# A change to a kernel

A Trainium2 kernel in raw Bass. Each change is traced through the code before it is run; then its result is given, and at the end why.

## The inputs

From the reference program:

~~~python
D_MODEL = 1024
BATCH = 1
SEQ = 256
DEPTH = 2
GROUP_WIDTH = D_MODEL // 4
HEAD_DIM = 64
N_FOX_HEADS = GROUP_WIDTH // HEAD_DIM
N_DIL_HEADS = GROUP_WIDTH // HEAD_DIM
N_DIFF_HEADS = GROUP_WIDTH // HEAD_DIM
DIFF_HALF = HEAD_DIM // 2
S5_CH = 16
S5_GROUPS = GROUP_WIDTH // S5_CH
S5_STATE = 64
BLOCK = 128
DIL_PAIRS = ((128, 1), (512, 4), (2048, 16))
REL_BUCKETS = 32
REL_MAX_EXACT = REL_BUCKETS // 2
REL_MAX_DIST = 2048
N_KEYS = 128
N_EXPERTS = N_KEYS * N_KEYS
PEER_HEADS = 8
PEER_TOPK = 16
PEER_QDIM = 256
PEER_CHUNK = 128
RMS_EPS = 1e-6
SPLIT_SIZES = [GROUP_WIDTH, GROUP_WIDTH, GROUP_WIDTH, N_FOX_HEADS,
               GROUP_WIDTH, GROUP_WIDTH, GROUP_WIDTH,
               GROUP_WIDTH, GROUP_WIDTH, GROUP_WIDTH,
               GROUP_WIDTH]
SPLIT_POINTS = [int(v) for v in np.cumsum(SPLIT_SIZES)[:-1]]
IN_WIDTH = int(sum(SPLIT_SIZES))
kernel_name = "hybrid_fox_dilated_diff_s5_peer"
~~~

The reference program's inputs, by name, type and shape:

~~~text
x: float32 [1, 256, 1024]
w_in: float32 [2, 1024, 2564]
b_forget: float32 [2, 4]
w_out: float32 [2, 1024, 1024]
norm_mix: float32 [2, 1024]
norm_ffn: float32 [2, 1024]
fox_q_norm: float32 [2, 64]
fox_k_norm: float32 [2, 64]
dil_q_norm: float32 [2, 64]
dil_k_norm: float32 [2, 64]
diff_q_norm: float32 [2, 32]
diff_k_norm: float32 [2, 32]
diff_lambda: float32 [2, 4, 32]
diff_out_norm: float32 [2, 64]
rel_bias: float32 [32, 8]
s5_a_re: float32 [2, 16, 64]
s5_a_im: float32 [2, 16, 64]
s5_log_dt: float32 [2, 16]
s5_b_re: float32 [2, 16, 64, 16]
s5_b_im: float32 [2, 16, 64, 16]
s5_c_re: float32 [2, 16, 16, 64]
s5_c_im: float32 [2, 16, 16, 64]
s5_d: float32 [2, 16, 16]
s5_glu_w: float32 [2, 256, 256]
s5_glu_b: float32 [2, 256]
peer_wq: float32 [2, 1024, 2048]
peer_keys: float32 [2, 8, 2, 128, 128]
peer_u: float32 [2, 16384, 1024]
peer_v: float32 [2, 16384, 1024]
~~~

## The kernel

This version passes the check below. Parts that the changes do not touch are left out, as marked.

~~~python
import math
from contextlib import ExitStack
import numpy as np
import concourse.bass as bass
from concourse import mybir
ALU = mybir.AluOpType
ACT = mybir.ActivationFunctionType
AX = mybir.AxisListType.X
F32 = mybir.dt.float32
U32 = mybir.dt.uint32
P = 128
D = 1024
SEQ = 256
NB = SEQ // P
DEPTH = 2
KC = D // P
GW = D // 4
HD = 64
NH = GW // HD
DH = HD // 2
S5_G, S5_C, S5_N = 16, 16, 64
NJ = S5_G * S5_N // P
BUCKETS, MAX_EXACT, MAX_DIST = 32, 16, 2048
NK = 128
NE = NK * NK
PH, TOPK = 8, 16
HP = 2 * PH
SLOTS = PH * TOPK
EPS = 1e-6
NEG = -1.0e30
RING_G = 4
HELD = 2 * RING_G
RING = 10
PASSES = DEPTH * NB
HALVES = SLOTS // RING_G
IN_SPLIT = [GW, GW, GW, NH, GW, GW, GW, GW, GW, GW, GW]
IN_ORDER = [7, 10, 8, 9, 1, 2, 0, 3, 5, 6, 4]
IN_W = sum(IN_SPLIT)
SU, FF = 3 * GW, 4 * GW
ZQ_W = FF + NH
KV_W = IN_W - ZQ_W
KEYS, VALS = 0, 3 * GW
BANK_CUTS = [0, 512, 1024, 1536, 1796, 2308, IN_W]
FIRST_CUTS = (0, 1024, 1796, IN_W)
WIN_SLOTS = 3
WIN_AT = 2560
GROUPS = (2, 2, 0, 1)
KEY_GROUPS = (2, 0, 1)
KEYS_DONE = (5, 8, 11)
OUT_CUTS = (0, 2, 4, 6, KC)
R_FQ, R_FK, R_DQ, R_DK = 0, 64, 128, 192
R_CQ, R_CK = 256, 288
R_CO = 320
R_BF = 384
R_LAM = 388
R_LC = 516
R_SD = 520
R_GB = 776
R_W = 1032
C_ID, C_GAIN = 0, 128
C_REST = C_GAIN + 2 * DEPTH * KC
C_TRI, C_ONE, C_MASK, C_TAU = C_REST, C_REST + 128, C_REST + 256, C_REST + 384
C_HM2, C_HM4, C_IOTA = C_REST + 512, C_REST + 514, C_REST + 518
C_FLIP = C_REST + 534
C_W = C_FLIP + 128
S_AR, S_AI, S_DT = 0, 8, 16
S_BR, S_BI = 24, 24 + NJ * S5_C
S_CR = S_BI + NJ * S5_C
S_CI = S_CR + GW
S_W = S_CI + GW
TWO_PI = 2.0 * math.pi
PI_A = 6.28125
PI_B = 0.0019340515136718750
PI_C = TWO_PI - PI_A - PI_B
ROUND = 12582912.0
def bc(ap, axis, n):
    dims = [list(d) for d in ap.ap]
    dims.insert(axis, [0, n])
    return bass.AP(ap.tensor, ap.offset, dims)
def rep(ap, n):
    return bass.AP(ap.tensor, ap.offset, [list(ap.ap[0]), [0, n]])
class Order:
    def __init__(self, eng, sem):
        self.eng, self.sem, self.n = eng, sem, 0
    def __call__(self, ins):
        ins.then_inc(self.sem, 1)
        self.n += 1
        self.eng.wait_ge(self.sem, self.n)
    def free(self, ins):
        ins.then_inc(self.sem, 1)
        self.n += 1
    def join(self):
        self.eng.wait_ge(self.sem, self.n)
def plan_steps():
    project = [[f"project {k}", f"project {k + 1}"] for k in range(0, KC, 2)]
    start = [["rows 0", "square 0"], ["mean 0", "project 0", "project 1"], ["project 2"], ["project 3", "project 4"],
             ["project 5"], ["row", "project 6", "project 7", "z"]]
    middle = [["s5 in", "lam", "qk sums"],
              ["bu", "qk scale 0"],
              ["keys 0", "turn back 0"],
              ["logits 0", "softmax 0", "turn back 1"],
              ["logits 2", "differ 0", "scan 0"],
              ["weights 0", "keys 1", "softmax 1", "scan 1"],
              ["heads 0", "logits 4", "differ 1", "qk scale 1"],
              ["weights 1", "logits 5", "softmax 2", "turn on 0"],
              ["keys 2", "weights 2", "heads 1", "inverse 2", "turn on 1"],
              ["heads 2", "logits 6", "co sums"],
              ["logits 7", "y 0", "softmax 3", "co scale"],
              ["weights 3", "y 1", "s5 out", "inverse 3"],
              ["heads 3", "gate rows"],
              ["glu", "mixed rows 0"],
              ["out 0", "gated"],
              ["mixed rows 1", "out 1"],
              ["out 2"],
              ["out 3"],
              ["rows 1", "square 1", "gain"],
              ["query 0", "mean 1"]]
    search = [["score 0", "query 1", "best 0"], ["score 1", "query 2", "best 1"], ["score 2", "query 3", "pairs 0"],
              ["score 3", "ids 0"], ["best 2"], ["best 3"]]
    spread = [["pairs 1"], [], ["ids 1"], [], ["pairs 2"], [], [], ["ids 2"], [], [], ["pairs 3"], [], [], ["ids 3"]]
    tail = [["pairs 1"], ["ids 1"], ["pairs 2"], ["ids 2"], ["pairs 3"], ["ids 3"]]
    mix = start + middle + search
    assert len(mix) <= HALVES
    plan = []
    def do(names, n):
        for name in names:
            word = name.rsplit(" ", 1)
            if word[-1].isdigit():
                plan.append((word[0], n, int(word[1])))
            else:
                plan.append((name, n, 0))
    first = [["steps 0", "rows 0", "lines", "square 0", "phases 0", "sines 0", "mean 0", "tables 0"],
             ["columns 0", "columns 1", "columns 2", "columns 3", "z 0"],
             ["columns 4", "s5 in", "qk sums 1", "turned 0", "row", "columns 5", "bu", "qk scale 2", "lam"],
             ["keys 0", "columns 6", "columns 7", "turn back 0", "z 1", "next square"],
             ["logits 0", "softmax 0", "next rows", "turn back 1"],
             ["logits 2", "differ 0", "qk sums 2", "next mean", "scan 0"],
             ["columns 8", "weights 0", "softmax 1", "qk scale 3", "scan 1"],
             ["columns 9", "heads 0", "columns 10", "keys 1", "columns 11", "differ 1", "z 2", "qk sums 3", "turn on 0"],
             ["weights 1", "logits 4", "logits 5", "next columns 0", "next columns 1", "qk scale 1", "softmax 2", "turn on 1"],
             ["keys 2", "next columns 2", "weights 2", "heads 1", "next columns 3", "inverse 2"],
             ["heads 2", "logits 6", "co sums"],
             ["logits 7", "y 0", "next columns 4", "softmax 3", "steps 1", "co scale", "phases 1", "angles 0"],
             ["weights 3", "y 1", "next columns 5", "s5 out", "inverse 3", "angles 1"],
             ["heads 3", "gate rows", "angles 2"],
             ["glu", "angles 3", "mixed rows 0"],
             ["out 0", "gated", "angles 4", "sines 1", "mixed rows 1", "out 1", "out 2", "tables 1", "out 3"],
             ["next columns 6", "rows 1", "next columns 7", "next z", "square 1", "gain", "query 4", "turned 1", "mean 1", "score 4"],
             ["quick 0", "best 4", "pairs 4", "query 5", "score 5", "query 1", "score 1", "ids 4", "query 2", "score 2", "best 5", "pairs 5",
              "query 3", "score 3"]]
    for names in first:
        do(names, 0)
    inner = [["ids 5", "best 1"], ["rows 0", "best 2"], ["best 3"],
             ["project 0", "project 1", "project 2", "pairs 1", "ids 1"],
             ["project 3", "project 4", "project 5", "pairs 2", "ids 2"],
             ["row", "project 6", "project 7", "pairs 3", "ids 3", "z"]]
    for n in range(PASSES):
        if n == 0:
            own = [[name for name in names if name.split()[0] in ("best", "pairs", "ids")] for names in inner]
            mixing = [[name for name in names if name.split()[0] not in ("best", "pairs", "ids")] for names in inner] + middle + search
        else:
            own = tail if n + 1 < PASSES else spread
            mixing = mix if n + 1 < PASSES else []
        assert len(mixing) <= HALVES
        for i in range(HALVES):
            if n == PASSES - 1 and i == 0:
                plan.append(("h out", n, 0))
            plan.append(("dots", n, i))
            plan.append(("weigh", n, i))
            if i == 0 and n:
                plan.append(("gathered", n - 1, 0))
            if i == 0:
                plan.append(("rows of v", n, i))
            if i < len(own):
                do(own[i], n)
            if i < len(mixing):
                do(mixing[i], n + 1)
            if i:
                plan.append(("rows of v", n, i))
    plan.append(("gathered", PASSES - 1, 0))
    return plan
def trunk(nc, x_in, w_in, w_out, row_in, gain_ffn, s5_in, glu_w, peer_wq, keys_t, table_uv,
          rel_bias, const_in, bucket_in, out):
    ctx = ExitStack()
    with ctx:
        def sb(name, shape, dt=F32):
            return ctx.enter_context(nc.sbuf_tensor(name, shape, dt))
        def sem(name):
            return ctx.enter_context(nc.semaphore(name))
        ring = sb("ring", [P, RING, 2 * D])
        W = sb("W", [P, 16384])
        x = sb("x", [P, NB, D])
        h = sb("h", [P, NB, D])
        hT = sb("hT", [P, KC, P])
        zkv = sb("zkv", [P, NB, KV_W])
        bias = sb("bias", [P, 2 * NH, SEQ])
        cst = sb("cst", [P, C_W])
        row = sb("row", [P, R_W])
        s5t = sb("s5t", [P, 3072])
        small = sb("small", [P, 416])
        mags = sb("mags", [P, DEPTH, NJ])
        ids = sb("ids", [P, NB, SLOTS], U32)
        gates = sb("gates", [P, NB, SLOTS])
        dots = sb("dots", [P, HELD])
        acts = sb("acts", [P, HELD])
        weights = sb("weights", [P, HELD])
        diag = sb("diag", [P, HELD, P])
        key_rows = sb("key_rows", [P, HP * NK])
        win = W[:, WIN_AT:WIN_AT + WIN_SLOTS * IN_W].rearrange("p (k n) -> p k n", n=IN_W)
        wout_halves = [W[:, c0:c0 + 4096].rearrange("p (k n) -> p k n", k=KC // 2) for c0 in (8192, 4096)]
        wq_first = W[:, 12288:16384].rearrange("p (k n) -> p k n", k=KC)
        wq_slots = [W[:, 2560 + 4096 * i:6656 + 4096 * i].rearrange("p (k n) -> p k n", k=KC) for i in range(2)]
        ring_u, ring_v = ring[:, :, 0:D], ring[:, :, D:2 * D]
        pool = ring[:, :, :].rearrange("p a d -> p (a d)")
        wq_early = pool[:, 16384:20480].rearrange("p (k n) -> p k n", k=KC)
        def wq_at(n, i):
            if i == 0:
                return wq_first
            return wq_early if n == 0 and i == 1 else wq_slots[i % 2]
        first_at = [t.rearrange("p (k n) -> p k n", k=KC) for t in (
            W[:, 8192:16384], pool[:, 0:KC * (FIRST_CUTS[2] - FIRST_CUTS[1])],
            pool[:, 8192:8192 + KC * (FIRST_CUTS[3] - FIRST_CUTS[2])])]
        T = W[:, 0:8192]
        ident, tri = cst[:, C_ID:C_ID + P], cst[:, C_TRI:C_TRI + P]
        triones = cst[:, C_TRI:C_TRI + 2 * P]
        flip = cst[:, C_FLIP:C_FLIP + P]
        ones, causal = cst[:, C_ONE:C_ONE + P], cst[:, C_MASK:C_MASK + P]
        hm2, hm4 = cst[:, C_HM2:C_HM2 + 2], cst[:, C_HM4:C_HM4 + 4]
        mixed = h
        def zq_of(n):
            return h[:, n % NB, :]
        def by(ap, n):
            return ap.rearrange("p (n k) -> p n k", k=n)
        cosT, sinT = by(s5t[:, 0:1024], P), by(s5t[:, 1024:2048], P)
        bT = by(s5t[:, 2048:2560], P)
        cR, cI = s5t[:, 2560:2816], s5t[:, 2816:3072]
        pbuf = by(T[:, 0:1024], SEQ)
        um = by(T[:, 0:1024], P)
        pT = by(T[:, 1024:2048], P)
        qm = T[:, 2048:3072]
        kT = T[:, 3072:3584].rearrange("p (i k) -> p i k", k=SEQ)
        ybuf, sbuf, gT = T[:, 3584:3840], T[:, 3840:4096], T[:, 1024:1280]
        s5a, s5b, s5c, s5d = [by(T[:, 4096 + 1024 * i:5120 + 1024 * i], P) for i in range(4)]
        sq = T[:, 4096:5632].rearrange("p (a n) -> p a n", a=2)
        sq_first = pool[:, 14336:14848].rearrange("p (a n) -> p a n", a=2)
        gain_f, gain_rows = T[0:1, 1024:2048], T[:, 1024:2048]
        co_sq, skip = T[:, 7168:7424], T[:, 7424:7680]
        v16, i16f, best = by(T[:, 0:256], TOPK), by(T[:, 256:512], TOPK), by(T[:, 512:640], TOPK)
        posf, idf = T[:, 640:768], [T[:, 768:896], T[:, 896:1024]]
        i16, pos = by(T[:, 1024:1280].bitcast(U32), TOPK), by(T[:, 1280:1408].bitcast(U32), TOPK)
        posd = T[:, 1408:1536].bitcast(U32)
        cand = by(T[:, 1536:2048], 2 * P)
        hit = T[:, 2048:2560].rearrange("p (n k a) -> p n k a", k=TOPK, a=TOPK)
        kts, z_f = by(key_rows[:, :], NK), small[:, 412:416]
        qts, sc2 = by(W[:, 10752:11776], P), by(W[:, 11776:12288], NK)
        next_hT = diag
        mix_rstd, ffn_rstd = [small[:, 8 + b:9 + b] for b in range(NB)], [small[:, 408 + b:409 + b] for b in range(NB)]
        def gain_cols(n, i):
            c0 = C_GAIN + (2 * (n // NB) + i) * KC
            return cst[:, c0:c0 + KC]
        ps = ctx.enter_context(nc.psum_tensor("ps", [P, 8, 512], F32))
        lines = nc.dram_tensor("lines", [2 * NH, 512], F32, kind="Internal").ap()
        s5_dram = nc.dram_tensor("s5_dram", [DEPTH - 1, P, 3072], F32, kind="Internal").ap()
        cst_in, x_load, x_load_1, line_in = sem("cst_in"), sem("x_load"), sem("x_load_1"), sem("line_in")
        bias_in, lines_out = sem("bias_in"), sem("lines_out")
        s5_in_done = [sem(f"s5_in_{n}") for n in range(DEPTH)]
        lines_ps, lines_copied = sem("lines_ps"), sem("lines_copied")
        s5_tabled, s5_out, out_stored = sem("s5_tabled"), sem("s5_out"), sem("out_stored")
        pair_in = [sem(f"pair_in{i}") for i in range(RING)]
        dots_done, gelu_done, weights_done, diag_ready, v_used = (
            sem("dots_done"), sem("gelu_done"), sem("weights_done"), sem("diag_ready"), sem("v_used"))
        x_done = sem("x_done")
        dve_step, act_step = sem("dve_step"), sem("act_step")
        win_in = [sem(f"win_in{k}") for k in range(WIN_SLOTS)]
        first_in = [sem(f"first_in{k}") for k in range(KC)]
        wq_in = [sem(f"wq_in{k}") for k in range(2)]
        wq_first_in, wq_early_in, wout_low_load = sem("wq_first_in"), sem("wq_early_in"), sem("wout_low_load")
        row_load, s5_load, glu_load, ffn_load, wout_load, keys_load = (
            sem("row_load"), sem("s5_load"), sem("glu_load"), sem("ffn_load"), sem("wout_load"),
            sem("keys_load"))
        sumsq, mean_inv, rstd, h_ready = sem("sumsq"), sem("mean_inv"), sem("rstd"), sem("h_ready")
        rows_ps, rows_dve, rows_act = sem("rows_ps"), sem("rows_dve"), sem("rows_act")
        next_ps, next_dve, next_act = sem("next_ps"), sem("next_dve"), sem("next_act")
        chunk_used, z_ps, z_dve, z_act = sem("chunk_used"), sem("z_ps"), sem("z_dve"), sem("z_act")
        s5_exp, s5_ang, s5_sin, s5_bx, s5_bt_ps = sem("s5_exp"), sem("s5_ang"), sem("s5_sin"), sem("s5_bx"), sem("s5_bt_ps")
        lam_sum, lam_exp = sem("lam_sum"), sem("lam_exp")
        qk_inv, qk_rstd, qk_ready = sem("qk_inv"), sem("qk_rstd"), sem("qk_ready")
        f_bias, f_ln, f_ready = sem("f_bias"), sem("f_ln"), sem("f_ready")
        keys_ps, keys_ready = sem("keys_ps"), sem("keys_ready")
        logit_ps, logit_max, p_exp, p_ready = sem("logit_ps"), sem("logit_max"), sem("p_exp"), sem("p_ready")
        pT_ps, pT_ready, o_ps, o_used = sem("pT_ps"), sem("pT_ready"), sem("o_ps"), sem("o_used")
        co_inv, co_rstd, co_ready = sem("co_inv"), sem("co_rstd"), sem("co_ready")
        uT_ps, um_ready, bu_ps, bu_used = sem("uT_ps"), sem("um_ready"), sem("bu_ps"), sem("bu_used")
        s5_state, y_ps, y_ready, g_ready = sem("s5_state"), sem("y_ps"), sem("y_ready"), sem("g_ready")
        gT_ps, gT_ready, glu_ps, glu_sum, glu_sig, mixed_ready = (
            sem("gT_ps"), sem("gT_ready"), sem("glu_ps"), sem("glu_sum"), sem("glu_sig"), sem("mixed_ready"))
        gain_ps, mT_ps, mT_dve, mT_act, wo_ps, x_ready = sem("gain_ps"), sem("mT_ps"), sem("mT_dve"), sem("mT_act"), sem("wo_ps"), sem("x_ready")
        head_q_ps, head_qT, head_sc, cst_rest = sem("head_q_ps"), sem("head_qT"), sem("head_sc"), sem("cst_rest")
        quick_ready = sem("quick_ready")
        qT_ps, qT_ready, sc_ps, sc_used = sem("qT_ps"), sem("qT_ready"), sem("sc_ps"), sem("sc_used")
        h_in_ps = sem("h_in_ps")
        best_sub, gate_exp, ids_ready, gates_ready = sem("best_sub"), sem("gate_exp"), sem("ids_ready"), sem("gates_ready")
        K_BANK, Q_BANK = (2, 6, 6), (3, 5, 7)
        def o_at(g):
            return ps[:, 3, 0:256] if g == 1 else ps[:, 7, 256:512]
        plan = plan_steps()
        def walk(steps):
            for name, n, i in plan:
                if name in steps:
                    steps[name](n, i)
        line = pool[0:BUCKETS + 2, 7168:7680]
        line_sb = pool[0:2 * NH, 7680:8192]
        tab = pool[0:BUCKETS + 2, 6656:6656 + 2 * NH]
        s5p = [T[:, 7168:7168 + S_W], pool[:, 15360:15360 + S_W]]
        angs = [by(T[:, 1024:2048], P), by(T[:, 2048:3072], P)]
        turn_counts = [by(T[:, 2048:3072], P), by(pool[:, 14336:15360], P)]
        bsc = [T[:, 6144:7168], pool[:, 10240:11264]]
        tables_at = [s5t[:, :], pool[:, 11264:14336]]
        def glu_at(n):
            c0 = 7168 if n == 0 else 2048
            return (T if n else pool)[:, c0:c0 + 2 * GW].rearrange("p (k n) -> p k n", k=2)
        def heads_of(i):
            return slice(i - 4, i - 3) if i >= 4 else slice(2 * i, 2 * i + 2)
        def searched(n, i):
            return {4: 1, 5: 2, 1: 3, 2: 4, 3: 5}[i] if n == 0 else 4 * n + i + 2
        def z_bank(n, bank):
            return (2, 3, 0, 1, 0, 1)[bank] if n == 0 or n == 1 and bank >= 4 else 2 + bank
        def norms(n, i):
            return {(0, 1): 2, (1, 0): 1}.get((n, i), 2 * n + i)
        def z_count(n, bank):
            return 6 * n + 1 + (bank + 2 * (n == 1)) % 6
        def z_counts(n, group):
            return (3 * n + 3, 4 * n + 4) if group is None else (3 * n + (1, 3, 3)[group], 4 * n + (1, 2, 4)[group])
        QK_HEADS = ((0, 16), (8, 16), (0, 4), (4, 8))
        def qk_count(n, i):
            return n + 3 if i == 0 else i
        block = ctx.enter_context(nc.Block())
        @block.sync
        def _(sp):
            x_rows = x_in.rearrange("(b p) d -> p b d", p=P)
            sp.dma_start(cst[:, 0:C_REST], const_in[:, 0:C_REST]).then_inc(cst_in, 16)
            sp.dma_start(x[:, 0, :], x_rows[:, 0, :]).then_inc(x_load, 16)
            sp.dma_start(line, bucket_in).then_inc(line_in, 16)
            sp.dma_start(tab, rel_bias).then_inc(line_in, 16)
            def load_columns(group, rows, k):
                c0, c1 = FIRST_CUTS[group:group + 2]
                src = w_in[0, :, c0:c1].rearrange("(k p) n -> p k n", p=P)
                sp.dma_start(first_at[group][:, rows, :], src[:, rows, :]).then_inc(first_in[k], 16)
            load_columns(0, slice(0, 2), 0)
            sp.dma_start(cst[:, C_REST:C_W], const_in[:, C_REST:C_W]).then_inc(cst_rest, 16)
            sp.dma_start(s5p[0], s5_in[0]).then_inc(s5_in_done[0], 16)
            for k in range(1, 4):
                load_columns(0, slice(2 * k, 2 * k + 2), k)
            load_columns(1, slice(0, 4), 4)
            sp.dma_start(row[:, :], row_in[0].partition_broadcast(P)).then_inc(row_load, 16)
            load_columns(1, slice(4, 8), 5)
            sp.dma_start(x[:, 1, :], x_rows[:, 1, :]).then_inc(x_load_1, 16)
            for k in range(2):
                load_columns(2, slice(4 * k, 4 * k + 4), 6 + k)
            sp.dma_start(s5p[1], s5_in[1]).then_inc(s5_in_done[1], 16)
            def load_chunk(n, k):
                slot = k % WIN_SLOTS
                w = FIRST_CUTS[2] if n == 1 else IN_W
                sp.dma_start(win[:, slot, 0:w], w_in[n // NB, k * P:(k + 1) * P, 0:w]).then_inc(win_in[slot], 16)
# ... lines 365 to 422 left out
        def _(a):
            step = Order(a, act_step)
            def state_steps(_, n):
                a.wait_ge(s5_in_done[n], 16)
                a.activation(small[:, 16:24], s5p[n][:, S_DT:S_DT + NJ], ACT.Exp).then_inc(s5_exp, 1)
            def phases(_, n):
                a.wait_ge(s5_ang, 2 * n + 1)
                a.activation(mags[:, n, :], small[:, 24:32], ACT.Exp).then_inc(s5_exp, 1)
            def lines_out(n, i):
                a.wait_ge(lines_ps, 1)
                a.activation(line_sb, ps[0:2 * NH, 0, :], ACT.Copy).then_inc(lines_copied, 1)
            def sines(_, n):
                sinT, cosT = by(tables_at[n][:, 1024:2048], P), by(tables_at[n][:, 0:1024], P)
                a.wait_ge(s5_ang, 2 * n + 2)
                a.activation(sinT, angs[n], ACT.Sin).then_inc(s5_sin, 1)
                a.activation(cosT, angs[n], ACT.Sin, scale=0.5).then_inc(s5_sin, 1)
            def turned(_, n):
                if n:
                    a.wait_ge(s5_bt_ps, n + 1)
                    a.activation(tables_at[n][:, 2048:2560], ps[:, 0, :], ACT.Copy).then_inc(s5_tabled, 1)
            def square(n, i):
                m, b = norms(n, i), n % NB
                if i == 0:
# ... lines 446 to 455 left out
                a.activation(T[:, 0:D] if i else h[:, b, :], x[:, b, :], ACT.Square, accum_out=small[:, 0:1]).then_inc(sumsq, 1)
            def mean(n, i):
                a.wait_ge(mean_inv, norms(n, i) + 1)
                a.activation((mix_rstd, ffn_rstd)[i][n % NB], small[:, 4:5], ACT.Sqrt).then_inc(rstd, 1)
            def next_square(n, i):
                square(n + 1, 0)
            def next_mean(n, i):
                mean(n + 1, 0)
            def next_rows(n, i):
                a.wait_ge(next_ps, 1)
                for k in range(4, KC):
                    a.activation(next_hT[:, k, :], ps[:, 1, (k - 4) * P:(k - 3) * P], ACT.Copy,
                                 scale=gain_cols(n, 0)[:, k:k + 1]).then_inc(next_act, 1)
            def next_z(n, i):
                z_out(n + 1, 2)
            def rows(n, i):
                m = 2 * n + i
                a.wait_ge(cst_in, 16)
                a.wait_ge(rows_ps, m + 1)
                for k in range(4, KC):
                    a.activation(hT[:, k, :], ps[:, 3 + 2 * i, (k - 4) * P:(k - 3) * P], ACT.Copy,
                                 scale=gain_cols(n, i)[:, k:k + 1]).then_inc(rows_act, 1)
            def layer_row(n, i):
                if n % NB == 0:
                    a.wait_ge(lam_sum, n // NB + 1)
                    a.activation(small[:, 42:44], small[:, 40:42], ACT.Exp).then_inc(lam_exp, 1)
            def z_out(n, i):
                b = n % NB
                a.wait_ge(rstd, norms(n, 0) + 1)
                kv = zkv[:, b, :].rearrange("p (s k) -> p s k", s=2)
                for bank, dst in ((1, kv[:, :, 512:768]), (2, kv[:, :, 0:256]), (4, kv[:, :, 256:512]), (5, zq_of(n)[:, 256:512])):
                    if n == 0 and bank // 2 != i or n == 1 and (bank >= 4) != (i == 2):
                        continue
                    a.wait_ge(z_ps, z_count(n, bank))
                    src = ps[:, z_bank(n, bank), 0:BANK_CUTS[bank + 1] - BANK_CUTS[bank]]
                    a.activation(dst, src if bank == 5 else by(src, 256), ACT.Copy, scale=mix_rstd[b]).then_inc(z_act, 1)
            def s5_inputs(n, i):
                a.wait_ge(uT_ps, n + 1)
                if n == 0:
                    a.wait_ge(cst_rest, 16)
                else:
                    a.wait_ge(ids_ready, searched(n - 1, 3))
                u2 = T[:, 0:1024].rearrange("p (h j t) -> p h j t", h=2, j=4)
                for j in range(4):
                    a.activation(u2[:, :, j, :], by(ps[:, 2, 0:256], P), ACT.Copy, scale=hm4[:, j:j + 1]).then_inc(um_ready, 1)
            def keys(n, g):
                b = n % NB
                nk = P * (b + 1)
                a.wait_ge(keys_ps, 3 * n + g + 1)
                a.wait_ge(logit_ps, 4 * n + (0, 2, 3)[g])
                tq = by(ps[:, Q_BANK[g], 0:256], P)
                hm, c = (hm2, 2) if g else (hm4, 4)
                q4 = qm[:, 0:256 * c].rearrange("p (i c t) -> p i c t", i=2, c=c)
                for j in range(c):
                    a.activation(q4[:, :, j, :], tq, ACT.Copy, scale=hm[:, j:j + 1]).then_inc(keys_ready, 1)
                a.activation(kT[:, :, 0:nk], ps[:, K_BANK[g], 0:2 * nk].rearrange("p (i k) -> p i k", k=nk), ACT.Copy)\
                    .then_inc(keys_ready, 1)
            def qk_sums(n, i):
                if i in (0, 2):
                    a.wait_ge(f_bias, n + 1)
                    step(a.activation(small[:, 56:60], small[:, 48:52], ACT.Abs))
                    step(a.activation(small[:, 56:60], small[:, 56:60], ACT.Exp, scale=-1.0))
                    a.activation(small[:, 64:68], small[:, 56:60], ACT.Ln, bias=1.0).then_inc(f_ln, 1)
                a.wait_ge(qk_inv, qk_count(n, i))
                h0, h1 = QK_HEADS[i]
                inv, rs = [small[:, c:c + 32].rearrange("p (a n) -> p a n", a=2)[:, :, h0:h1] for c in (96, 128)]
                a.activation(rs, inv, ACT.Sqrt).then_inc(qk_rstd, 1)
            def softmax(n, g):
                nk = P * (n % NB + 1)
                lg = ps[:, 2:4, :].rearrange("p c n -> p (c n)")
                a.wait_ge(logit_max, 4 * n + g + 1)
                if 4 * n + g:
                    a.wait_ge(pT_ps, 4 * n + g)
                    a.wait_ge(p_ready, 4 * n + g)
                for i in range(4):
                    a.activation(pbuf[:, i, 0:nk], lg[:, i * nk:(i + 1) * nk], ACT.Exp, bias=small[:, 72 + i:73 + i],
                                 accum_out=small[:, 80 + i:81 + i]).then_inc(p_exp, 1)
# ... lines 533 to 544 left out
            def co_sums(n, i):
                a.wait_ge(co_inv, n + 1)
                a.activation(small[:, 196:200], small[:, 192:196], ACT.Sqrt).then_inc(co_rstd, 1)
            def s5_output(n, i):
                a.wait_ge(y_ready, n + 1)
                a.activation(ybuf, ybuf, ACT.Gelu_apprx_tanh).then_inc(g_ready, 1)
            def gate_rows(n, i):
                a.wait_ge(gT_ps, n + 1)
                a.wait_ge(o_ps, 4 * n + 4)
                a.activation(gT, ps[:, 6, 0:256], ACT.Copy).then_inc(gT_ready, 1)
            def glu_out(n, i):
                a.wait_ge(glu_sum, n + 1)
                a.activation(sbuf, sbuf, ACT.Sigmoid).then_inc(glu_sig, 1)
            def mixed_rows(n, i):
                a.wait_ge(mT_ps, 2 * n + i + 1)
                k = 4 + 2 * i
                a.activation(hT[:, k:k + 2, :], by(ps[:, 5, i * 256:i * 256 + 256], P), ACT.Copy).then_inc(mT_act, 1)
            def query(n, i):
                if i == 4:
                    a.wait_ge(head_q_ps, 1)
                    a.activation(qts[:, 0:2, :], by(ps[:, 6, 0:256], P), ACT.Copy).then_inc(head_qT, 1)
                    return
                if i == 5:
                    a.wait_ge(qT_ps, 1)
                    a.activation(qts[:, 2:4, :], by(ps[:, 6, 256:512], P), ACT.Copy).then_inc(qT_ready, 1)
                    return
                a.wait_ge(qT_ps, 4 * n + i + 1)
                a.activation(qts[:, 4 * (i % 2):4 * (i % 2) + 4, :], by(ps[:, 6 + i % 2, :], P), ACT.Copy).then_inc(qT_ready, 1)
            def find_ids(n, i):
                heads = heads_of(i)
                part = gates[:, n % NB, TOPK * heads.start:TOPK * heads.stop]
                a.wait_ge(best_sub, searched(n, i))
                a.wait_ge(rstd, norms(n, 1) + 1)
                a.activation(part, part, ACT.Exp, scale=ffn_rstd[n % NB]).then_inc(gate_exp, 1)
            def h_out(n, i):
                a.wait_ge(h_ready, n + 1)
                a.wait_ge(qT_ready, 4 * n + 4)
                a.activation(ps[:, 6:8, :].rearrange("p c n -> p (c n)"), h[:, n % NB, :], ACT.Copy).then_inc(h_in_ps, 1)
            def take_dots(n, i):
                m, g = HALVES * n + i, i % 2
                if i == 0:
                    a.wait_ge(rstd, norms(n, 1) + 1)
                a.wait_ge(dots_done, RING_G * (m + 1))
                if m >= 2:
                    a.wait_ge(weights_done, m - 1)
                a.activation(acts[:, g * RING_G:(g + 1) * RING_G], dots[:, g * RING_G:(g + 1) * RING_G],
                             ACT.Gelu_apprx_tanh, scale=ffn_rstd[n % NB]).then_inc(gelu_done, 1)
            def weigh(n, i):
                m, g = HALVES * n + i, i % 2
                a.wait_ge(weights_done, m + 1)
                if m == 0:
                    a.wait_ge(z_ps, 8)
                if m >= 2:
                    a.wait_ge(v_used, RING_G * (m - 1))
                for s in range(g * RING_G, (g + 1) * RING_G):
                    a.activation(diag[:, s, :], ident, ACT.Copy, scale=weights[:, s:s + 1]).then_inc(diag_ready, 1)
            walk({"steps": state_steps, "phases": phases, "lines": lines_out, "sines": sines, "turned": turned, "square": square, "mean": mean, "rows": rows,
                  "next square": next_square, "next mean": next_mean, "next rows": next_rows, "next z": next_z,
                  "row": layer_row, "z": z_out, "s5 in": s5_inputs, "keys": keys, "qk sums": qk_sums, "softmax": softmax,
                  "weights": head_weights, "co sums": co_sums, "s5 out": s5_output, "gate rows": gate_rows, "glu": glu_out,
                  "mixed rows": mixed_rows, "query": query, "ids": find_ids, "h out": h_out, "dots": take_dots, "weigh": weigh})
        @block.vector
        def _(v):
            step = Order(v, dve_step)
            v.wait_ge(cst_in, 16)
            def reduce_angle(t, k):
                step(v.tensor_scalar(k, t, 1.0 / TWO_PI, ROUND, ALU.mult, ALU.add))
                step(v.tensor_scalar(k, k, ROUND, None, ALU.subtract))
                for part in (PI_A, PI_B, PI_C):
                    step(v.scalar_tensor_tensor(out=t, in0=k, scalar=-part, in1=t, op0=ALU.mult, op1=ALU.add))
            def phases(_, n):
                ar, ai = s5p[n][:, S_AR:S_AR + NJ], s5p[n][:, S_AI:S_AI + NJ]
                th, kk = small[:, 208:216], small[:, 216:224]
# ... lines 618 to 626 left out
            def turn_by(n, i):
                ang, counts = angs[n], turn_counts[n]
                if i == 0:
                    step(v.tensor_tensor(ang, bc(small[:, 208:216], 2, P), bc(cst[:, C_TAU:C_TAU + P], 1, NJ), ALU.mult))
                    step(v.tensor_scalar(counts, ang, 1.0 / TWO_PI, ROUND, ALU.mult, ALU.add))
                    step(v.tensor_scalar(counts, counts, ROUND, None, ALU.subtract))
                elif i < 4:
                    step(v.scalar_tensor_tensor(out=ang, in0=counts, scalar=-(PI_A, PI_B, PI_C)[i - 1], in1=ang,
                                                op0=ALU.mult, op1=ALU.add))
                else:
                    v.tensor_scalar(ang, ang, 3.1415925, -3.1415925, ALU.min, ALU.max).then_inc(s5_ang, 1)
            def angles(_, i):
                turn_by(1, i)
            def tables(_, n):
                ar, ai, mag = s5p[n][:, S_AR:S_AR + NJ], s5p[n][:, S_AI:S_AI + NJ], mags[:, n, :]
                at = tables_at[n]
# ... lines 643 to 678 left out
            def turned(_, n):
                if n == 0:
                    v.wait_ge(s5_bt_ps, 1)
                    v.tensor_copy(tables_at[0][:, 2048:2560], ps[:, 4, :]).then_inc(s5_tabled, 1)
            def mean(n, i):
                m = norms(n, i)
                v.wait_ge(sumsq, m + 1)
                if m:
                    v.wait_ge(rstd, m)
                step(v.tensor_scalar(small[:, 4:5], small[:, 0:1], 1.0 / D, EPS, ALU.mult, ALU.add))
                v.reciprocal(small[:, 4:5], small[:, 4:5]).then_inc(mean_inv, 1)
            def rows(n, i):
                v.wait_ge(rows_ps, 2 * n + i + 1)
                v.tensor_tensor(hT[:, 0:4, :], by(ps[:, 2 + 2 * i, :], P), bc(gain_cols(n, i)[:, 0:4], 2, P), ALU.mult)\
                    .then_inc(rows_dve, 1)
            def next_mean(n, i):
                mean(n + 1, 0)
            def next_rows(n, i):
                v.wait_ge(next_ps, 1)
                v.tensor_tensor(next_hT[:, 0:4, :], by(ps[:, 0, :], P), bc(gain_cols(n, 0)[:, 0:4], 2, P), ALU.mult)\
                    .then_inc(next_dve, 1)
            def gain(n, i):
                b = n % NB
                v.wait_ge(x_ready, n + 1)
                if n:
                    v.wait_ge(gain_ps, n)
                else:
                    v.wait_ge(ffn_load, 16)
                gains = ps[:, 2:4, :].rearrange("p c n -> p (c n)") if n else gain_rows
                v.tensor_tensor(h[:, b, :], x[:, b, :], gains, ALU.mult).then_inc(h_ready, 1)
                v.wait_ge(h_ready, n + 1)
# ... lines 710 to 721 left out
            def lam_out(n, i):
                if n % NB:
                    return
                v.wait_ge(lam_exp, n // NB + 1)
                step(v.tensor_tensor(nlam, small[:, 43:44], small[:, 42:43], ALU.subtract))
                step(v.tensor_tensor(nlam, nlam, row[:, R_LC:R_LC + 1], ALU.subtract))
            nlam = small[:, 44:45]
            def z_out(n, i):
                b = n % NB
                v.wait_ge(rstd, norms(n, 0) + 1)
                for bank, c0, c1, dst in ((0, 0, 512, zq_of(n)[:, 512:1024]), (3, 0, GW, zq_of(n)[:, 0:GW]), (3, GW, GW + NH, z_f)):
                    if n == 0 and bank // 2 != i:
                        continue
                    v.wait_ge(z_ps, z_count(n, bank))
                    v.tensor_scalar(dst, ps[:, z_bank(n, bank), c0:c1], mix_rstd[b], None, ALU.mult).then_inc(z_dve, 1)
# ... lines 737 to 797 left out
            def s5_scan(n, c):
                buf = (s5a, s5b)[c]
                for j in range(NJ):
                    init = 0.0 if n % NB == 0 else carry[:, c * NJ + j:c * NJ + j + 1]
                    step.free(v.tensor_tensor_scan(buf[:, j, :], rep(mags[:, n // NB, j:j + 1], P), buf[:, j, :], init,
                                                   ALU.mult, ALU.add))
                step.join()
# ... lines 805 to 817 left out
            def softmax(n, g):
                nk = P * (n % NB + 1)
                v.wait_ge(logit_ps, 4 * n + g + 1)
                lg = by(ps[:, 2:4, :].rearrange("p c n -> p (c n)")[:, 0:4 * nk], nk)
                step(v.reduce_max(small[:, 76:80], lg, AX))
                v.tensor_scalar(small[:, 72:76], small[:, 76:80], -1.0, None, ALU.mult).then_inc(logit_max, 1)
            def inverse(n, g):
                inv = small[:, 84 + 4 * (g % 2):88 + 4 * (g % 2)]
                v.wait_ge(p_exp, 16 * n + 4 * g + 4)
                v.reciprocal(inv, small[:, 80:84]).then_inc(p_ready, 1)
                v.wait_ge(p_ready, 4 * n + g + 1)
# ... lines 829 to 842 left out
            def heads(n, g):
                b = n % NB
                v.wait_ge(o_ps, 4 * n + g + 1)
                if g >= 2:
                    c0 = (g - 2) * GW
                    v.tensor_tensor(by(mixed[:, b, c0:c0 + GW], HD), by(o_at(g), HD),
                                    bc(small[:, 76 + 4 * g:80 + 4 * g], 2, HD), ALU.mult).then_inc(o_used, 1)
                else:
                    v.tensor_copy(mixed[:, b, 2 * GW + g * P:2 * GW + (g + 1) * P], o_at(g)[:, 0:P]).then_inc(o_used, 1)
            def co_sums(n, i):
                v.wait_ge(o_used, 4 * n + 2)
                co = mixed[:, n % NB, 2 * GW:3 * GW]
                step(v.tensor_tensor(co_sq, co, co, ALU.mult))
                step(v.reduce_sum(small[:, 192:196], by(co_sq, HD), AX))
                step(v.tensor_scalar(small[:, 192:196], small[:, 192:196], 1.0 / HD, EPS, ALU.mult, ALU.add))
                v.reciprocal(small[:, 192:196], small[:, 192:196]).then_inc(co_inv, 1)
            def co_scale(n, i):
                v.wait_ge(co_rstd, n + 1)
                co = by(mixed[:, n % NB, 2 * GW:3 * GW], HD)
                step(v.tensor_tensor(co, co, bc(small[:, 196:200], 2, HD), ALU.mult))
                v.tensor_tensor(co, co, bc(row[:, R_CO:R_CO + HD], 1, NH), ALU.mult).then_inc(co_ready, 1)
            def s5_output(n, i):
                step(v.tensor_tensor(skip, zq_of(n)[:, SU:SU + GW], row[:, R_SD:R_SD + GW], ALU.mult))
                v.wait_ge(y_ps, n + 1)
                v.tensor_tensor(ybuf, skip, ps[:, 6, 0:256], ALU.add).then_inc(y_ready, 1)
            def glu_out(n, i):
                v.wait_ge(glu_ps, n + 1)
                v.tensor_tensor(sbuf, ps[:, 6, 0:256], row[:, R_GB:R_GB + GW], ALU.add).then_inc(glu_sum, 1)
            def gated(n, i):
                v.wait_ge(glu_sig, n + 1)
                v.tensor_tensor(mixed[:, n % NB, 3 * GW:4 * GW], ybuf, sbuf, ALU.mult).then_inc(mixed_ready, 1)
            def mixed_rows(n, i):
                if i == 0:
                    v.wait_ge(mT_ps, 2 * n + 1)
                    v.tensor_copy(hT[:, 0:4, :], by(ps[:, 4, :], P)).then_inc(mT_dve, 1)
            def out_rows(n, i):
                if i == 3:
                    b = n % NB
                    v.wait_ge(wo_ps, n + 1)
                    v.tensor_tensor(x[:, b, :], x[:, b, :], ps[:, 2:4, :].rearrange("p c n -> p (c n)"), ALU.add).then_inc(x_ready, 1)
            def quick(n, i):
                scores = [ps[:, 2, k * NK:(k + 1) * NK] for k in range(2)]
                sums = cand[:, 0, 0:64]
# ... lines 886 to 892 left out
                step(v.tensor_tensor(by(sums, 8), bc(v16[:, 0, 0:8], 2, 8), bc(v16[:, 1, 0:8], 1, 8), ALU.add))
                step(v.max(best[:, 0, 0:8], sums))
                step.free(v.tensor_copy(i16f[:, 0:2, 0:8], i16[:, 0:2, 0:8]))
                step(v.max_index(pos[:, 0, 0:8], best[:, 0, 0:8], sums))
                pos_f = pos.rearrange("p n k -> p (n k)")[:, slots]
                for s in range(2):
# ... lines 899 to 906 left out
                step(v.scalar_tensor_tensor(out=idf[0][:, slots], in0=idf[0][:, slots], scalar=float(NK), in1=idf[1][:, slots],
                                            op0=ALU.mult, op1=ALU.add))
                v.tensor_copy(ids[:, 0, slots], idf[0][:, slots]).then_inc(quick_ready, 1)
                v.wait_ge(quick_ready, 1)
            def best_scores(n, i):
# ... lines 912 to 936 left out
                v.wait_ge(sc_used, searched(n, i))
            def pairs(n, i):
                heads = heads_of(i)
                two = [(k, cand[:, k - heads.start, :]) for k in range(heads.start, heads.stop)]
# ... lines 941 to 943 left out
                for k, c in two:
                    step.free(v.max(best[:, k, 0:8], c))
                step.join()
                for k, c in two:
                    step.free(v.max_index(pos[:, k, 0:8], best[:, k, 0:8], c))
                step.join()
                for k, c in two:
                    step.free(v.match_replace(c, best[:, k, 0:8], c, NEG))
                step.join()
                for k, c in two:
                    step.free(v.max(best[:, k, 8:16], c))
                step.join()
                for k, c in two:
                    step.free(v.max_index(pos[:, k, 8:16], best[:, k, 8:16], c))
                step.join()
            def find_ids(n, i):
# ... lines 960 to 963 left out
                g3 = by(gates[:, b, part], TOPK)
                v.tensor_tensor(g3, best[:, heads, :], bc(best[:, heads, 0], 2, TOPK), ALU.subtract).then_inc(best_sub, 1)
                step(v.tensor_copy(i16f[:, keys, :], i16[:, keys, :]))
                pos_f = pos.rearrange("p n k -> p (n k)")[:, part]
# ... lines 968 to 981 left out
                rest = slice(8, TOPK) if i == 4 else part
                v.tensor_copy(ids[:, b, rest], idf[0][:, rest]).then_inc(ids_ready, 1)
                v.wait_ge(gate_exp, searched(n, i))
                step(v.reduce_sum(small[:, 400:400 + count], g3, AX))
# ... lines 986 to 1002 left out
            def weigh(n, i):
                m, g, b = HALVES * n + i, i % 2, n % NB
                ss = slice(g * RING_G, (g + 1) * RING_G)
                v.wait_ge(gelu_done, m + 1)
                if m >= 2:
                    v.wait_ge(diag_ready, RING_G * (m - 1))
                v.tensor_tensor(weights[:, ss], acts[:, ss], gates[:, b, i * RING_G:(i + 1) * RING_G], ALU.mult)\
                    .then_inc(weights_done, 1)
            def gathered(n, i):
                b = n % NB
                v.wait_ge(v_used, SLOTS * (n + 1))
                v.tensor_tensor(x[:, b, :], x[:, b, :], ps[:, 0:2, :].rearrange("p c n -> p (c n)"), ALU.add).then_inc(x_done, 1)
            walk({"phases": phases, "angles": angles, "tables": tables, "turned": turned, "mean": mean, "rows": rows, "gain": gain,
                  "next mean": next_mean, "next rows": next_rows,
                  "row": layer_row, "lam": lam_out, "z": z_out, "qk sums": qk_sums, "qk scale": qk_scale, "turn back": turn_back,
                  "scan": s5_scan, "turn on": s5_turn_on, "softmax": softmax, "inverse": inverse, "differ": differ,
                  "heads": heads, "co sums": co_sums, "co scale": co_scale, "s5 out": s5_output, "glu": glu_out, "gated": gated,
                  "mixed rows": mixed_rows, "out": out_rows, "quick": quick, "best": best_scores, "pairs": pairs, "ids": find_ids,
                  "dots": take_dots, "weigh": weigh, "gathered": gathered})
        @block.tensor
        def _(pe):
# ... lines 1024 to 1045 left out
            def turned(_, n):
                pe.wait_ge(s5_bx, n + 1)
                if n:
                    pe.wait_ge(z_act, 6)
                for k in range(4):
                    mm = pe.transpose(ps[:, 4 - 4 * n, k * P:(k + 1) * P], bsc[n][:, 512 + k * P:512 + (k + 1) * P], ident)
                mm.then_inc(s5_bt_ps, 1)
            def lines_out(n, i):
                pe.wait_ge(line_in, 32)
                pe.matmul(ps[0:2 * NH, 0, :], tab, line, start=True, stop=True).then_inc(lines_ps, 1)
# ... lines 1056 to 1077 left out
            def next_rows(n, i):
                pe.wait_ge(x_load_1, 16)
                pe.wait_ge(z_dve, 3)
                pe.wait_ge(z_act, 2)
                for k in range(KC):
                    mm = pe.transpose(ps[:, k // 4, (k % 4) * P:(k % 4 + 1) * P], x[:, 1, k * P:(k + 1) * P], ident)
                mm.then_inc(next_ps, 1)
            def next_columns(n, i):
                k = KC - 1 - i
                if i == 0:
                    pe.wait_ge(z_act, 4)
                for bank in (4, 5):
                    c0, c1 = BANK_CUTS[bank:bank + 2]
                    a0 = c0 - FIRST_CUTS[2]
                    mm = pe.matmul(ps[:, bank - 4, 0:c1 - c0], next_hT[:, k, :], first_at[2][:, k, a0:a0 + c1 - c0],
                                   start=(i == 0), stop=(i == KC - 1))
                    if i == KC - 1:
                        mm.then_inc(z_ps, 1)
            def project(n, k):
                if k == 0:
                    pe.wait_ge(rows_dve, 2 * n + 1)
# ... lines 1099 to 1110 left out
            def s5_inputs(n, i):
                pe.wait_ge(z_act, 4 * n + 4 if n else 1)
                pe.wait_ge(z_dve, 3 * n + 3 if n else 1)
                for j in range(2):
                    mm = pe.transpose(ps[:, 2, j * P:(j + 1) * P], zq_of(n)[:, SU + j * P:SU + (j + 1) * P], ident)
                mm.then_inc(uT_ps, 1)
# ... lines 1117 to 1146 left out
            def logits(n, j):
# ... lines 1148 to 1163 left out
                for i in part:
                    dst = lg[:, i * nk:(i + 1) * nk]
                    own = lg[:, i * nk + b * P:(i + 1) * nk]
                    if g < 2:
                        q, k = qm[:, g * 512 + i * P:g * 512 + (i + 1) * P], kT[:, g, 0:nk]
# ... lines 1169 to 1171 left out
                    if g == 2:
                        for s in range(b + 1):
                            ls = small[:, 352 + s * NH + i:353 + s * NH + i]
                            nls = small[:, 360 + s * NH + i:361 + s * NH + i]
                            pe.matmul(dst, tri if s == b else ones, rep(ls, nk), start=False, stop=False)
                            pe.matmul(own if s == b else dst, rep(nls, P), tri if s == b else triones, start=False, stop=False)
                        mm = pe.matmul(own, ident, causal, start=False, stop=True)
                    else:
                        t = i if g == 3 else NH + 2 * g + i // 2
# ... lines 1181 to 1218 left out
            def s5_y(n, i):
                if i == 0:
                    pe.wait_ge(s5_state, n + 1)
                    pe.wait_ge(keys_ready, KEYS_DONE[2] * n + KEYS_DONE[2])
                for j in range(4 * i, 4 * i + 4):
                    y = ps[:, 6, j * 32:(j + 1) * 32]
                    pe.matmul(y, s5c[:, j, :], cR[:, 32 * j:32 * (j + 1)], start=True, stop=False)
                    mm = pe.matmul(y, s5b[:, j, :], cI[:, 32 * j:32 * (j + 1)], start=False, stop=True)
                if i:
                    mm.then_inc(y_ps, 1)
            def gate_rows(n, i):
                pe.wait_ge(g_ready, n + 1)
                for j in range(2):
                    mm = pe.transpose(ps[:, 6, j * P:(j + 1) * P], ybuf[:, j * P:(j + 1) * P], ident)
                mm.then_inc(gT_ps, 1)
            def glu_out(n, i):
                pe.wait_ge(gT_ready, n + 1)
                pe.wait_ge(glu_load, 16 * (n + 1))
                for j in range(2):
                    mm = pe.matmul(ps[:, 6, 0:256], gT[:, j * P:(j + 1) * P], glu_at(n)[:, j, :], start=(j == 0), stop=(j == 1))
                mm.then_inc(glu_ps, 1)
            def mixed_rows(n, i):
                if i == 0:
                    pe.wait_ge(o_used, 4 * n + 4)
                    pe.wait_ge(co_ready, n + 1)
                    pe.wait_ge(pT_ready, 4 * n + 4)
                else:
                    pe.wait_ge(mixed_ready, n + 1)
                    pe.wait_ge(mT_act, 2 * n + 1)
                for k in range(6 * i, 6 + 2 * i):
                    mm = pe.transpose(ps[:, 4 + k // 4, (k % 4) * P:(k % 4 + 1) * P], mixed[:, n % NB, k * P:(k + 1) * P], ident)
                mm.then_inc(mT_ps, 1)
            def out_rows(n, i):
# ... lines 1252 to 1262 left out
                if i == 3:
                    mm.then_inc(wo_ps, 1)
            def query(n, q):
                part, q = (range(4), q) if q < 4 else (range(2 * q - 8, 2 * q - 6), 0)
                if q == 0:
# ... lines 1268 to 1283 left out
                mm.then_inc(qT_ps if part[-1] == 3 else head_q_ps, 1)
            def score(n, q):
                part, q = (range(4), q) if q < 4 else (range(2 * q - 8, 2 * q - 6), 0)
                if q == 0:
# ... lines 1288 to 1298 left out
            def add_rows(n, i):
# ... lines 1300 to 1306 left out
                for j in range(RING_G):
# ... lines 1308 to 1313 left out
                    mm.then_inc(v_used, 1)
            walk({"lines": lines_out, "turned": turned, "rows": rows, "project": project,
                  "columns": first_columns, "next rows": next_rows, "next columns": next_columns, "s5 in": s5_inputs, "bu": bu, "keys": keys,
                  "logits": logits, "weights": head_weights, "heads": heads, "y": s5_y, "gate rows": gate_rows, "glu": glu_out,
                  "mixed rows": mixed_rows, "out": out_rows, "query": query, "score": score, "rows of v": add_rows})
        @block.gpsimd
        def _(gp):
            gp.wait_ge(lines_copied, 1)
            gp.dma_start(lines, line_sb).then_inc(lines_out, 16)
            gp.wait_ge(lines_out, 16)
            for i in (4, 5, 6, 7, 0, 1, 2, 3):
                windows = bass.AP(lines.tensor, i * 512, [[1, P], [1, SEQ]])
                gp.dma_start(bias[:, i, :], windows).then_inc(bias_in, 16)
            for n in range(PASSES):
                b = n % NB
                for i in range(HALVES):
# ... lines 1330 to 1338 left out
                    for k in range(RING_G * i, RING_G * (i + 1)):
# ... lines 1340 to 1349 left out
                        gp.indirect_dma_start(ring[:, t % RING, :], None, table_uv,
                                              bass.IndirectOffsetOnAxis(ap=ids[:, b, k:k + 1], axis=0)).then_inc(pair_in[t % RING], 16)
def shape_constants(norm_mix, norm_ffn):
    c = np.zeros((P, C_W), np.float32)
# ... lines 1354 to 1382 left out
def mask_rows():
    c = np.zeros((2, 2 * NH), np.float32)
    c[0, :NH] = c[1, NH:] = 1.0
    return c
def layer_constants():
    c = np.zeros((DEPTH, 4), np.float32)
    for n in range(DEPTH):
        lam = 0.8 - 0.6 * math.exp(-0.3 * n)
        c[n] = lam, 1.0 - lam, n * NE, 0.0
    return c
def kernel(x, w_in, b_forget, w_out, norm_mix, norm_ffn, fox_q_norm, fox_k_norm, dil_q_norm, dil_k_norm,
# ... lines 1394 to 1397 left out
    L = DEPTH
    rows = np.concatenate([np.asarray(t).reshape(L, -1) for t in (
        fox_q_norm, fox_k_norm, dil_q_norm, dil_k_norm, diff_q_norm, diff_k_norm, diff_out_norm, b_forget,
        diff_lambda, layer_constants(), s5_d, s5_glu_b)], axis=1)
    def by_state(t):
        t = np.asarray(t)
        t = t.reshape((L, NJ, 2, S5_N) + t.shape[3:])
        t = np.moveaxis(t, 1, 3)
        return t.reshape((L, P, -1))
    def c_blocks(t):
        t = np.asarray(t)
        o = np.zeros((L, 2, S5_N, NJ, 2, S5_C), t.dtype)
        for g in range(2):
            o[:, g, :, :, g, :] = t.reshape(L, NJ, 2, S5_C, S5_N)[:, :, g].transpose(0, 3, 1, 2)
        return o.reshape(L, P, GW)
    parts = np.split(np.asarray(w_in), np.cumsum(IN_SPLIT)[:-1], axis=2)
    w_in = np.concatenate([parts[i] for i in IN_ORDER], axis=2)
    dt = np.repeat(np.asarray(s5_log_dt)[:, :, None], S5_N, axis=2)
# ... lines 1416 to 1426 left out
    args = {k: nc.dram_tensor(k, v.shape, mybir.dt.from_np(v.dtype), kind="ExternalInput").ap() for k, v in arrays.items()}
    out = nc.dram_tensor("out", (SEQ, D), F32, kind="ExternalOutput").ap()
# ... lines 1429 to 1432 left out
~~~

## The check

Each version is built for the chip and then run in the instruction-level simulator with its race detector on. The run must end, and the outputs must be finite and agree with the reference within bounds. A version can fail by a data race, a semaphore race, a deadlock, NaN or inf, wrong values, a read of memory that it has not written, or a refusal by the build. The simulator fills memory that was never written with NaN and refuses most reads of bytes that still belong to an earlier tile. The race detector takes semaphore waits and drains, with what follows from them, as order. Queue order serves between TensorE's matmuls and transposes, except in the row-tile case below; on another engine it does not order a compute instruction's write after an earlier compute instruction's read, whatever the distance. It also counts as data races, when nothing orders them, two engines on one PSUM bank and 32-partition quadrant, reads included; two matmuls from different row tiles of one tiling mode into one bank and quadrant; and two Pool instructions in which different Q7 cores both read or both write the same 16 partitions, the cores being counted from each operand's start partition. A wait on an engine's compute instruction covers its earlier compute instructions. Most reads of SBUF or PSUM bytes last written under another tensor's name are refused, padding included.

## Change 1, to the kernel above

~~~diff
--- before.py
+++ after.py
@@ -129,7 +129,7 @@
                 plan.append((word[0], n, int(word[1])))
             else:
                 plan.append((name, n, 0))
-    first = [["steps 0", "rows 0", "lines", "square 0", "phases 0", "sines 0", "mean 0", "tables 0"],
+    first = [["rows 0", "steps 0", "lines", "square 0", "phases 0", "sines 0", "mean 0", "tables 0"],
              ["columns 0", "columns 1", "columns 2", "columns 3", "z 0"],
              ["columns 4", "s5 in", "qk sums 1", "turned 0", "row", "columns 5", "bu", "qk scale 2", "lam"],
              ["keys 0", "columns 6", "columns 7", "turn back 0", "z 1", "next square"],
@@ -146,18 +146,18 @@
              ["glu", "angles 3", "mixed rows 0"],
              ["out 0", "gated", "angles 4", "sines 1", "mixed rows 1", "out 1", "out 2", "tables 1", "out 3"],
              ["next columns 6", "rows 1", "next columns 7", "next z", "square 1", "gain", "query 4", "turned 1", "mean 1", "score 4"],
-             ["quick 0", "best 4", "pairs 4", "query 5", "score 5", "query 1", "score 1", "ids 4", "query 2", "score 2", "best 5", "pairs 5",
-              "query 3", "score 3"]]
+             ["quick 0", "best 4", "pairs 4", "query 5", "score 5", "query 1", "score 1", "ids 4", "best 5", "pairs 5"]]
     for names in first:
         do(names, 0)
-    inner = [["ids 5", "best 1"], ["rows 0", "best 2"], ["best 3"],
-             ["project 0", "project 1", "project 2", "pairs 1", "ids 1"],
+    inner = [["ids 5", "query 2", "score 2", "best 1"], ["best 2"], ["query 3", "score 3", "pairs 1", "ids 1", "rows 0"],
+             ["best 3", "project 0", "project 1", "project 2"],
              ["project 3", "project 4", "project 5", "pairs 2", "ids 2"],
              ["row", "project 6", "project 7", "pairs 3", "ids 3", "z"]]
     for n in range(PASSES):
         if n == 0:
-            own = [[name for name in names if name.split()[0] in ("best", "pairs", "ids")] for names in inner]
-            mixing = [[name for name in names if name.split()[0] not in ("best", "pairs", "ids")] for names in inner] + middle + search
+            late = ("query", "score", "best", "pairs", "ids")
+            own = [[name for name in names if name.split()[0] in late] for names in inner]
+            mixing = [[name for name in names if name.split()[0] not in late] for names in inner] + middle + search
         else:
             own = tail if n + 1 < PASSES else spread
             mixing = mix if n + 1 < PASSES else []
~~~

### Trace

1. The diff, in order.
 - Hunk 1, `first[0]`: "rows 0" goes ahead of "steps 0". Only ACT runs both (`hT`, `small[:, 16:24]`, `rows_act`, `s5_exp`).
 - Hunk 2, the end of `first`: "query 2", "score 2", "query 3", "score 3" leave. They touch `wq_slots`, `qts`, query banks 6 and 7, the score banks, `qT_ps`, `qT_ready`.
 - Hunk 2, `inner`: query 2/score 2 go to half 0, query 3/score 3 to half 2. "pairs 1"/"ids 1" move from half 3 to half 2, "rows 0" of pass 1 from half 1 to half 2, "best 3" from half 2 to half 3.
 - Hunk 3, pass 0 only: the filter for `own` gains query and score, so they are planned with n = 0.

2. Hunk 1. The walk filters by name. PE and Vector have no "steps", so their streams are unchanged. ACT now waits `cst_in` and `rows_ps >= 1`, copies four chunks of `hT`, then waits `s5_in_done[0]` and does the Exp. Can `rows_ps` 1 need the Exp? PE's printed table walks rows first and has no step before it; part of its rows body is left out. Vector's "phases" comes after its "rows", and its own stream order is as it was. The Exp writes `small[:, 16:24]`, bytes that rows do not touch, and is signalled by its own `s5_exp`. The order of `s5_exp` increments (steps, then phases) is kept. No cycle shows.

3. The plan that results. `mixing` is [], [], ["rows 0"], [project 0-2], [project 3-5], [row, project 6, 7, z], then middle (20) and search (6): 32 = HALVES, so the assertion holds. `own` is: half 0 ids 5, query 2, score 2, best 1; half 1 best 2; half 2 query 3, score 3, pairs 1, ids 1; half 3 best 3; half 4 pairs 2, ids 2; half 5 pairs 3, ids 3. Own steps carry n = 0 and mixing steps n = 1, as needed. Nothing is lost or doubled.

4. Counts. `searched(0, i)` gives 4:1, 5:2, 1:3, 2:4, 3:5. The best order is 4, 5, 1, 2, 3, and so is the ids order; pairs likewise. `sc_used`, `best_sub`, `gate_exp` and `ids_ready` therefore meet their numbers. `qT_ps` gets 1 from query 5 (`part[-1] == 3`), 2 from query 1, 3 from query 2, 4 from query 3; ACT's `a.wait_ge(qT_ps, 4 * n + i + 1)` asks 3 and 4. These agree.

5. Does `hT` survive until query 3? The query body is partly left out; if it multiplies by `hT`, "rows 0" of pass 1 must not overwrite it first. In half 2 own precedes mixing, so PE issues query 3, score 3, then the transposes for rows. Vector and ACT write `hT` only after `rows_ps >= 3`. The Trainium skill's tensor engine page states that matmuls start and complete in program order, so that increment covers query 3.

6. `qts` reuse. ACT's query 2 writes `qts[:, 0:4]`, which score 4 and score 5 read. It waits `qT_ps >= 3`, incremented by PE after score 5 and score 1 in its queue; same in-order completion. Query 3 writes `qts[:, 4:8]` after `qT_ps >= 4`, past score 1. Closed.

7. Weights against the window. Query 2 reads `wq_slots[0]`, W 2560 to 6656, and query 3 W 6656 to 10752. Pass 1's window covers W 2560 to 10252 (3 x 2564 columns). The waits in front of `load_chunk` are left out. Any count of `qT_ps` that proved query 3 finished still proves it; it is only met later. Can SP stalling there starve anything up to half 2? Dots need the pair gathers, which GpSimd issues, and not the window. Projects start in half 3, after query 3.

8. Score banks against rows and projects. Rows 0 of pass 1 uses banks 2 and 3 (`2 + 2 * i`, `3 + 2 * i`). The score banks and the rows waits are partly left out. Before the change Vector's rows 0 stood between best 2 and best 3, so a working PE wait could ask at most `sc_used` 4. Now best 2 is in half 1 and rows 0 in half 2, with best 3 in half 3: the same relation, so no wait of at most 4 can stick. Project 0 writes banks 2 to 5 for pass 1 and could need `sc_used` 5. Best 3 is in half 3 on Vector and wants score 3, which PE issues in half 2. Met.

9. A deadlock through the ring? Half 0: PE runs rows of v 0, query 2, score 2. ACT runs dots 0, weigh 0, ids 5, query 2. Vector runs dots 0, weigh 0, ids 5, best 1. Score 2's ACT copy waits only behind ids 5's Exp, which needs `best_sub` 2 from Vector; Vector there waits on ACT's `gate_exp`, and on nothing later on PE. Best 1 uses score 1 from the prologue. Half 1: best 2 uses score 2. Half 2: ACT's query 3 waits `qT_ps` 4; PE reaches it after rows of v 1, whose diagonals ACT made in half 1. Weigh 2 asks `v_used` 4, given by half 0. ACT then does ids 1 and rows 0; Vector ids 1 and rows 0: same order. Half 3: dots slot 15 reuses ring slot 5, so pair 5 must be used, from half 1. Weigh 3 asks `v_used` 8, from halves 0 and 1. So Vector reaches best 3 even if PE stands at project 0. No cycle.

10. Ids in time. Half i gathers slots 4i to 4i + 3. Quick gives slots 0 to 7, ids 4 slots 8 to 15, ids 5 in half 0 slots 16 to 31, wanted from half 4. Ids 1 in half 2 gives 32 to 63, wanted from half 8; ids 2 in half 4 gives 64 to 95; ids 3 in half 5 gives 96 to 127. All precede their halves with room for the ring's prefetch. Ring slots 8 and 9 hold `wq_early` for query 1, which stays in the prologue. GpSimd's waits in front of those gathers are left out; a wait on PE's `qT_ps`, even for 4, would be met without dots 2.

11. Vector scratch. Best 3 now follows pairs 1 and ids 1. `v16`, `i16`, `best` and `pos` are indexed by head, and best 5 already follows ids 4 in the prologue. `cand` is written and used on Vector's own queue; parts of best, pairs and ids are left out, but pairs' visible steps end in `step.join()`, and best ends with `v.wait_ge(sc_used, searched(n, i))`.

12. PSUM in the new places. Query 2 uses bank 6 and query 3 bank 7; PE's neighbours there, rows of v, accumulate in banks 0 and 1. ACT's readers of banks 6 and 7 are the earlier query copies, in unchanged order; the PE waits for them are left out. `h out`, which writes banks 6 and 7, belongs only to the last pass. `wout_halves[0]` covers W 8192 to 12288, `qts` and `sc2` included; its load's waits are left out, and it must also follow the window chunks that pass 1's projects read.

13. Weighing. No printed line breaks a count, an alias or an order. The riskiest new access is query 3 just ahead of rows 0 in half 2; PE order plus `rows_ps` closes it. What remains is a left-out load wait that leaned on the old early queries. The forecast is that the version passes.

Verdict before the run: it passes the check (chance of passing: 82 in 100).

### Result

The version passed the check. It also gave the right result on a Trainium2 chip.

## Why change 1 passed

A near version deadlocked:

~~~text
DeadlockException: Deadlock detected!
simulate(): machine quiescent with 25 timeline(s) still parked — deadlock:
  core 0 I-2540: parked on SemWait { wait: SyncWait { sync_type: semaphore, id: 124, ant_name: Some("gelu_done"), wait_mode: sem_ge_imm, wait_value: Some(2), wait_reg: None }, receive_overhead_ns: 7 }
  core 0 I-363: parked on SemWait { wait: SyncWait { sync_type: semaphore, id: 218, ant_name: Some("qT_ps"), wait_mode: sem_ge_imm, wait_value: Some(7), wait_reg: None }, receive_overhead_ns: 8 }
[cut]
~~~

From that version to this one:

~~~diff
--- before.py
+++ after.py
@@ -150,12 +150,13 @@
     for names in first:
         do(names, 0)
-    inner = [["ids 5", "query 2", "score 2", "best 1"], ["query 3", "score 3", "best 2"], ["rows 0", "best 3"],
-             ["project 0", "project 1", "project 2", "pairs 1", "ids 1"],
+    inner = [["ids 5", "query 2", "score 2", "best 1"], ["best 2"], ["query 3", "score 3", "pairs 1", "ids 1", "rows 0"],
+             ["best 3", "project 0", "project 1", "project 2"],
              ["project 3", "project 4", "project 5", "pairs 2", "ids 2"],
              ["row", "project 6", "project 7", "pairs 3", "ids 3", "z"]]
     for n in range(PASSES):
         if n == 0:
-            own = [[name for name in names if name.split()[0] in ("best", "pairs", "ids")] for names in inner]
-            mixing = [[name for name in names if name.split()[0] not in ("best", "pairs", "ids")] for names in inner] + middle + search
+            late = ("query", "score", "best", "pairs", "ids")
+            own = [[name for name in names if name.split()[0] in late] for names in inner]
+            mixing = [[name for name in names if name.split()[0] not in late] for names in inner] + middle + search
         else:
             own = tail if n + 1 < PASSES else spread
~~~

The easiest break is the pass number that the moved steps carry. In each half of pass 0, `own` steps are planned as pass 0 and `mixing` steps as pass 1. The new `late = ("query", "score", "best", "pairs", "ids")` puts query 2 and query 3 in `own`, so ACT's `a.wait_ge(qT_ps, 4 * n + i + 1)` asks 3 and 4. Query 5, query 1, query 2 and query 3 raise `qT_ps` to 1, 2, 3 and 4.

The near version filtered only "best", "pairs" and "ids", so query 2 of half 0 became pass 1's and asked 4 + 2 + 1 = 7. That is the message's `qT_ps` value. That query and the next could bring `qT_ps` to at most 3 and 4 before the later pass-1 steps, which need ACT. ACT stops in half 0 and never runs dots of half 1. Vector's `v.wait_ge(gelu_done, m + 1)` with m = 1 is then the likely owner of the other printed wait, 2. The rule comes from the code: a wait's target must be reachable by increments that do not lie behind that wait.

Query 3 also stands before rows 0 in half 2, so PE reads pass 0's rows first if the left-out query body uses `hT`.

The trace in hindsight. The forecast was right. Steps 3 and 4 decided it: the moved steps carry n = 0, and targets 3 and 4 match the counts.
Step 1, "Hunk 3, pass 0 only": the diff has two hunks, and that filter is in the second.
Step 7, "Pass 1's window covers W 2560 to 10252": that is the three slots' extent; `load_chunk` for n = 1 fills 1796 columns a slot, so the last load ends at 2560 + 2 x 2564 + 1796 = 9484. It still overlaps both query slots.
Steps 5, 7, 8, 10, 11 and 12 leaned partly on left-out lines (query, rows, loads, gathers, best). The pass settles those doubts for the simulator; the chip run gave the right result.

To carry over. When a step moves between lists that a scheduler expands with different pass numbers, check which number the filter gives it, then count its semaphore target against the increments that can come before it.
